# A change to a kernel

A Trainium2 kernel in Tile for eight cores. Each change is traced through the code before it is run; then its result is given, and at the end why.

## The inputs

From the reference program:

~~~python
D_MODEL = 2048
BATCH = 1
SEQ = 256
DEPTH = 2
CHUNK = 64
QBLOCK = 128
N_MIXERS = 2
N_SB_LAYERS = (DEPTH + 1) // 2
N_ML_LAYERS = DEPTH // 2
EPS = 1e-6
SB_HEADS = 16
SB_HEAD_DIM = D_MODEL // SB_HEADS
SB_WIDTH = SB_HEADS * SB_HEAD_DIM
ML_HEADS = 8
ML_QK_DIM = (D_MODEL // 2) // ML_HEADS
ML_V_DIM = D_MODEL // ML_HEADS
ML_QK_WIDTH = ML_HEADS * ML_QK_DIM
ML_V_WIDTH = ML_HEADS * ML_V_DIM
ML_IN_WIDTH = 2 * ML_QK_WIDTH + 2 * ML_V_WIDTH + 2 * ML_HEADS
N_GROUPS = 4
EXPERTS_PER_GROUP = 8
N_EXPERTS = N_GROUPS * EXPERTS_PER_GROUP
TOP_K = 2
EXPERT_FF = D_MODEL // 8
kernel_name = "hybrid_stickbreaking_mlstm_hmoe"
_drawn_inputs = setup_float32
def setup_float32(seed: int = 0) -> dict:
    key = jax.random.key(0)
    ks = jax.random.split(key, 20)
    f32 = jnp.float32
    nrm = lambda k, shape, scale: jax.random.normal(k, shape, f32) * scale
    x = nrm(ks[0], (BATCH, SEQ, D_MODEL), 1.0)
    norm_mix = 1.0 + nrm(ks[1], (DEPTH, D_MODEL), 0.01)
    norm_ffn = 1.0 + nrm(ks[2], (DEPTH, D_MODEL), 0.01)
    norm_final = 1.0 + nrm(ks[3], (D_MODEL,), 0.01)
    sb_w_in = nrm(ks[4], (N_SB_LAYERS, D_MODEL, 3 * SB_WIDTH), D_MODEL ** -0.5)
    sb_w_out = nrm(ks[5], (N_SB_LAYERS, SB_WIDTH, D_MODEL), SB_WIDTH ** -0.5)
    ml_w_in = nrm(ks[6], (N_ML_LAYERS, D_MODEL, ML_IN_WIDTH), D_MODEL ** -0.5)
    ml_b_i = nrm(ks[7], (N_ML_LAYERS, ML_HEADS), 0.1)
    ml_b_f = jnp.linspace(3.0, 6.0, ML_HEADS, dtype=f32)[None, :] + nrm(ks[8], (N_ML_LAYERS, ML_HEADS), 0.1)
    ml_g_head = 1.0 + nrm(ks[9], (N_ML_LAYERS, ML_V_WIDTH), 0.01)
    ml_w_out = nrm(ks[10], (N_ML_LAYERS, ML_V_WIDTH, D_MODEL), ML_V_WIDTH ** -0.5)
    moe_w_group = nrm(ks[11], (DEPTH, D_MODEL, N_GROUPS), D_MODEL ** -0.5)
    moe_b_group = nrm(ks[12], (DEPTH, N_GROUPS), 0.01)
    moe_w_expert = nrm(ks[13], (DEPTH, D_MODEL, N_EXPERTS), D_MODEL ** -0.5)
    moe_b_expert = nrm(ks[14], (DEPTH, N_EXPERTS), 0.01)
    moe_w1 = nrm(ks[15], (DEPTH, N_EXPERTS, D_MODEL, EXPERT_FF), D_MODEL ** -0.5)
    moe_w3 = nrm(ks[16], (DEPTH, N_EXPERTS, D_MODEL, EXPERT_FF), D_MODEL ** -0.5)
    moe_w2 = nrm(ks[17], (DEPTH, N_EXPERTS, EXPERT_FF, D_MODEL), EXPERT_FF ** -0.5)
    return {"x": x, "norm_mix": norm_mix, "norm_ffn": norm_ffn, "norm_final": norm_final,
            "sb_w_in": sb_w_in, "sb_w_out": sb_w_out,
            "ml_w_in": ml_w_in, "ml_b_i": ml_b_i, "ml_b_f": ml_b_f, "ml_g_head": ml_g_head,
            "ml_w_out": ml_w_out,
            "moe_w_group": moe_w_group, "moe_b_group": moe_b_group,
            "moe_w_expert": moe_w_expert, "moe_b_expert": moe_b_expert,
            "moe_w1": moe_w1, "moe_w3": moe_w3, "moe_w2": moe_w2}
def setup_float32(seed=0):
    import zlib
    import numpy as np
    out = dict(_drawn_inputs(seed))
    spreads = {}
    factors = {'norm_final': 34.599,
     'ml_b_i': 64.0,
     'ml_g_head': 13.208,
     'moe_b_group': 2.768,
     'moe_b_expert': 2.706}
    for name, (base, spread) in spreads.items():
        noise = np.random.default_rng([zlib.crc32(name.encode()), seed]).standard_normal(out[name].shape)
        drawn = base * np.exp(spread * noise) if base else spread * noise
        out[name] = __import__('jax').numpy.asarray(drawn.astype(out[name].dtype))
    for name, factor in factors.items():
        out[name] = (out[name] * factor).astype(out[name].dtype)
    return out
def setup_inputs():
    return {k: jnp.asarray(v).astype(jnp.bfloat16) for k, v in setup_float32(0).items()}
~~~

## The kernel

This version passes the check below. Parts that the changes do not touch are left out, as marked.

~~~python
from concourse import mybir
import concourse.bass as bass
from concourse.libnrt import PhysicalAddress, get_dma_mask_from_physical
BF = mybir.dt.bfloat16
F32 = mybir.dt.float32
I32 = mybir.dt.int32
AF = mybir.ActivationFunctionType
ALU = mybir.AluOpType
AX = mybir.AxisListType
GROUPS = [list(range(8))]
EPS = 1e-6
D = 2048
INFLIGHT = 0.875
CAP = 32
def input_shard_spec():
    c = ("core_a", "core_b", "hbm")
    return {
        "sb_w_out": (None, None, c),
        "ml_w_out": (None, None, c),
        "moe_w1": (None, c, None, None),
        "moe_w3": (None, c, None, None),
        "moe_w2": (None, c, None, None),
        "moe_w_group": (None, c, None),
        "moe_w_expert": (None, c, None),
    }
def kernel(tc, ins, outs):
    nc = tc.nc
    with ExitStack() as es:
        es.enter_context(nc.allow_low_precision(reason="bf16 operands"))
        _body(tc, nc, ins, outs, es)
from contextlib import ExitStack
def _body(tc, nc, ins, outs, es):
    consts = es.enter_context(tc.sbuf_pool(name="consts", bufs=1))
    wp = es.enter_context(tc.sbuf_pool(name="wp", bufs=1))
    act = es.enter_context(tc.sbuf_pool(name="act", bufs=1))
    tmp = es.enter_context(tc.sbuf_pool(name="tmp", bufs=1))
    pp = es.enter_context(tc.psum_pool(name="pp", bufs=5))
    ps = es.enter_context(tc.psum_pool(name="ps", bufs=3))
    spid = nc.sync.partition_id()
    vpid = nc.vector.partition_id()
    def big(dt=F32):
        return pp.tile([128, 512 if dt == F32 else 1024], dt, name="big", tag="big")
    def small(dt=F32):
        return ps.tile([128, 512 if dt == F32 else 1024], dt, name="small", tag="small")
    def exchange(*items):
        with tc.collective(replica_groups=GROUPS, shared_outs=[i[0] for i in items], sems=len(items)) as cc:
            ns = [cc.remote_dma_broadcast_einops(o, i, remote_sem=r, sizes={"p": 16} if "h" in pat else None, **{kind: pat}) for (o, i, kind, pat), r in zip(items, cc.sems)]
            for it, r, n in zip(items, cc.sems, ns):
                cc.wait_inc(r, n, acquire=[it[0]])
    NOSYNC = mybir.DependencyInfo(mybir.DependencyClass.NoSync, mybir.DependencyReason.SCHED_ONLY)
    SYNC = mybir.DependencyInfo(mybir.DependencyClass.Sync, mybir.DependencyReason.DATA)
    LNEXP = "natural_log_exp_and_others"
    def lnexp_after(prev):
        p = nc.scalar.preload_act_table_set(LNEXP)
        if prev is not None:
            tc.add_manual_dep(p.ins, prev.ins.name, NOSYNC, reason="table order")
    chain = []
    def wdma(out, in_, mb=0.25, free=False):
        halves = [(out, in_)]
        if not free:
            n = out.shape[1] // 2
            mb /= 2
            halves = [(out[:, :n], in_[:, :n]), (out[:, n:], in_[:, n:])]
        for o, i in halves:
            d = nc.sync.dma_start(out=o, in_=i)
            left = (INFLIGHT if sum(c[1] for c in chain) > 6 else 1.0) - mb
            if not free:
                for p, pmb in reversed(chain):
                    left -= pmb
                    if left < -0.01:
                        tc.add_manual_dep(d.ins, p.ins.name, SYNC, reason="dma pacing")
                        break
            chain.append((d, mb))
    vec0 = consts.tile([32, 128], BF, name="vec0")
    nc.scalar.dma_start(out=vec0[:], in_=ins["norm_mix"].rearrange("l (j p) -> (l j) p", p=128))
    x_in = ins["x"][0]
    xn = act.tile([128, 2, D], BF, name="xn", tag="xn")
    xv = x_in.rearrange("(a p) d -> p a d", p=128)
    for h in range(2):
        wdma(xn[:, :, 1024 * h : 1024 * h + 1024], xv[:, :, 1024 * h : 1024 * h + 1024], 0.5, True)
    vecs = consts.tile([64, 128], BF, name="vecs")
    nc.scalar.dma_start(out=vecs[0:32, :], in_=ins["norm_ffn"].rearrange("l (j p) -> (l j) p", p=128))
    nc.scalar.dma_start(out=vecs[32:48, :], in_=ins["norm_final"].rearrange("(j p) -> j p", p=128))
    nc.scalar.dma_start(out=vecs[48:64, :], in_=ins["ml_g_head"][0].rearrange("(j p) -> j p", p=128))
    xown = act.tile([128, 2, 256], BF, name="xown")
    wq = wp.tile([128, 16, 768], BF, name="wq", tag="wq")
    wqs = ins["sb_w_in"][0].rearrange("(j p) c -> p j c", p=128)
    for s in range(3):
        for h in range(2):
            wdma(wq[:, 8 * h : 8 * h + 8, 256 * s : 256 * s + 256], wqs[:, 8 * h : 8 * h + 8, bass.ds(spid * 256 + 2048 * s, 256)], 0.5, True)
    gfb = consts.tile([128, 256], BF, name="gfb")
    wo = []
    def load_wo(i):
        w = ins["sb_w_out" if i == 0 else "ml_w_out"][0].rearrange("(j p) c -> p j c", p=128)
        wo.append(wp.tile([128, 16, 256], BF, name=f"wo{i}", tag="wo"))
        for h in range(4):
            wdma(wo[i][:, 4 * h : 4 * h + 4, :], w[:, 4 * h : 4 * h + 4, :])
    def load_moe(l):
        w13 = [wp.tile([128, 4, 4, 512], BF, name=f"w13_{q}") for q in range(4)]
        w2 = [wp.tile([128, 8, 512], BF, name=f"w2_{q}") for q in range(4)]
        for q in range(4):
            for u, nm in enumerate(("moe_w1", "moe_w3")):
                for e in range(4):
                    wdma(
                        w13[q][:, e, :, 256 * u : 256 * u + 256],
                        ins[nm][l, e, 512 * q : 512 * q + 512, :].rearrange("(j p) f -> p j f", p=128),
                    )
        for e in range(4):
            for q in range(4):
                wdma(w2[q][:, 2 * e : 2 * e + 2, :], ins["moe_w2"][l, e, :, 512 * q : 512 * q + 512].rearrange("(a p) d -> p a d", p=128))
        return w13, w2
    wifb = consts.tile([128, 2, 16], BF, name="wifb")
    nc.sync.dma_start(out=wifb[:], in_=ins["ml_w_in"][0][bass.ds(spid * 256, 256), 6144:6160].rearrange("(a p) c -> p a c", p=128))
    row = consts.tile([1, 344], BF, name="row")
    nc.sync.dma_start(out=row[:, 88:344], in_=ins["norm_final"][bass.ds(spid * 256, 256)].rearrange("(o c) -> o c", o=1))
    load_wo(0)
    moe_w = load_moe(0)
    wm = wp.tile([128, 16, 768], BF, name="wm", tag="wq")
    wms = ins["ml_w_in"][0].rearrange("(j p) c -> p j c", p=128)
    for h in range(4):
        hs = slice(4 * h, 4 * h + 4)
        wdma(wm[:, hs, 0:256], wms[:, hs, bass.ds(spid * 128 + spid % 2 * 896, 256)])
    for u in range(2):
        for h in range(4):
            hs = slice(4 * h, 4 * h + 4)
            wdma(wm[:, hs, 256 + 256 * u : 512 + 256 * u], wms[:, hs, bass.ds(spid * 256 + 2048 + 2048 * u, 256)])
    lnexp_after(None)
    identf = consts.tile([128, 128], F32, name="identf")
    nc.gpsimd.memset(identf[:], 0.0)
    nc.gpsimd.affine_select(out=identf[:], in_=identf[:], pattern=[[-1, 128]], compare_op=ALU.not_equal, fill=1.0, base=0, channel_multiplier=1)
    ident = consts.tile([128, 128], BF, name="ident")
    nc.vector.tensor_copy(ident[:], identf[:])
    gT = consts.tile([128, 6, 16], F32, name="gT")
    onesb = consts.tile([128, 128], BF, name="onesb")
    nc.vector.memset(onesb[:], 1.0)
    mbias = consts.tile([128, 128], BF, name="mbias")
    nc.gpsimd.memset(mbias[:], 0.0)
    nc.gpsimd.affine_select(out=mbias[:], in_=mbias[:], pattern=[[1, 128]], compare_op=ALU.is_gt, fill=-1e30, base=0, channel_multiplier=-1)
    uincl = consts.tile([128, 128], F32, name="uincl")
    nc.gpsimd.memset(uincl[:], 1.0)
    nc.gpsimd.affine_select(out=uincl[:], in_=uincl[:], pattern=[[1, 128]], compare_op=ALU.is_ge, fill=0.0, base=0, channel_multiplier=-1)
    nrev = consts.tile([128, 128], F32, name="nrev")
    nc.gpsimd.memset(nrev[:], -1.0)
    nc.gpsimd.affine_select(out=nrev[:], in_=nrev[:], pattern=[[-1, 128]], compare_op=ALU.is_ge, fill=0.0, base=0, channel_multiplier=1)
    epsb = consts.tile([128, 1], F32, name="epsb")
    nc.vector.memset(epsb[:], EPS)
    onesf = consts.tile([128, 128], F32, name="onesf")
    nc.vector.memset(onesf[:], 1.0)
    nonesf = consts.tile([128, 128], F32, name="nonesf")
    nc.vector.memset(nonesf[:], -1.0)
    oneb = consts.tile([128, 1], BF, name="oneb")
    nc.vector.memset(oneb[:], 1.0)
    ustr = consts.tile([128, 128], BF, name="ustr")
    nc.gpsimd.memset(ustr[:], 1.0)
    nc.gpsimd.affine_select(out=ustr[:], in_=ustr[:], pattern=[[1, 128]], compare_op=ALU.is_gt, fill=0.0, base=0, channel_multiplier=-1)
    iota1 = consts.tile([128, 32], BF, name="iota1")
    nc.gpsimd.iota(iota1[:], pattern=[[1, 32]], base=1, channel_multiplier=0, allow_small_or_imprecise_dtypes=True)
    rep = consts.tile([32, 4, 8, 16], BF, name="rep")
    nc.gpsimd.memset(rep[:], 0.0)
    nc.gpsimd.affine_select(out=rep[:], in_=rep[:], pattern=[[-1, 4], [-4, 8], [0, 16]], compare_op=ALU.not_equal, fill=1.0, base=0, channel_multiplier=1)
    sl_i = consts.tile([128, 1], I32, name="sl_i")
    nc.gpsimd.iota(sl_i[:], pattern=[[0, 1]], base=0, channel_multiplier=1)
    nc.vector.tensor_single_scalar(sl_i[:], sl_i[:], 15, op=ALU.bitwise_and)
    sidl = consts.tile([128, 2], F32, name="sidl")
    for h in range(2):
        nc.vector.tensor_scalar(sidl[:, h : h + 1], sl_i[:], 1.0 + 16 * h, None, ALU.add)
    cbias = consts.tile([128, 128], BF, name="cbias")
    nc.gpsimd.memset(cbias[:], 0.0)
    nc.gpsimd.affine_select(out=cbias[:], in_=cbias[:], pattern=[[1, 128]], compare_op=ALU.is_ge, fill=1e30, base=0, channel_multiplier=-1)
    wrb = consts.tile([128, 2, 2, 36], BF, name="wrb")
# ... lines 171 to 178 left out
    rbb = consts.tile([128, 2, 36], BF, name="rbb")
    mlb = consts.tile([128, 2, 8], BF, name="mlb")
    def rstd_of(ssq, n, name):
        v = tmp.tile([128, 2], F32, name="rv")
        nc.scalar.activation(v[:], ssq, AF.Ln, scale=1.0 / n, bias=epsb[:])
        r = act.tile([128, 2], F32, name=name)
        nc.scalar.activation(r[:], v[:], AF.Exp, scale=-0.5)
        return r
    E = mybir.EngineType
    es.enter_context(tc.manual_schedule(engines={E.PE, E.DVE, E.Activation}))
    mm = lambda o, l, r, st=False: nc.tensor.matmul(o, lhsT=l, rhs=r, start=st, stop=True, skip_group_check=True)
    def warm(n, after=None):
        pt = small()
        for i in range(n):
            d = nc.tensor.matmul(pt[:].rearrange("p (a b) -> p a b", a=4), lhsT=ident[:], rhs=onesb[:].unsqueeze(1).to_broadcast([128, 4, 128]), start=True, stop=True)
            if after is not None and i == 0:
                tc.add_manual_dep(d.ins, after.ins.name, SYNC, reason="clock")
    def gains(dst, v, n):
        pt = small(BF)
        nc.tensor.transpose(pt[:, 0:n], v[:], ident[0:n, 0:n])
        nc.vector.tensor_copy(dst, pt[:, 0:n].rearrange("p (a b) -> p a b", b=16))
    warm(6)
    gains(gT[:, 0:2, :], vec0, 32)
    ssq0 = act.tile([128, 2, 2], F32, name="ssq0")
    junk = act.tile([128, 1024], BF, name="junk", tag="C")
    hT = act.tile([128, 16, 256], BF, name="hT")
    lo = act.tile([128, 16, 256], BF, name="lo", tag="lo")
    tps = []
    for q in range(4):
# ... lines 208 to 212 left out
        if q % 2 == 0:
            nc.vector.tensor_tensor(hT[:, 4 * q : 4 * q + 4, :], tp[:].rearrange("p (k t) -> p k t", k=4), gT[:, 0, 4 * q : 4 * q + 4].unsqueeze(2).to_broadcast([128, 4, 256]), ALU.mult)
        else:
            for k in range(4):
                nc.scalar.activation(hT[:, 4 * q + k, :], tp[:, 256 * k : 256 * k + 256], AF.Copy, scale=gT[:, 0, 4 * q + k : 4 * q + k + 1])
    for h in range(2):
        for a in range(2):
            nc.scalar.activation(junk[:], xn[:, a, 1024 * h : 1024 * h + 1024], AF.Square, accum_out=ssq0[:, a, h : h + 1])
    for j in range(16):
        nc.vector.scalar_tensor_tensor(lo[:, j, :], tps[j // 4][:, 256 * (j % 4) : 256 * (j % 4) + 256], gT[:, 0, j : j + 1], hT[:, j, :], ALU.mult, ALU.subtract)
    ss0 = act.tile([128, 2], F32, name="ss0")
    nc.vector.tensor_tensor(ss0[:], ssq0[:, :, 0], ssq0[:, :, 1], ALU.add)
    rs0 = rstd_of(ss0[:], D, "rs0")
    rB = act.tile([128, 1, 256], F32, name="rB", tag="pay")
    def proj_t(pt, s, half):
        for h in range(2):
            for j in range(8 * half, 8 * half + 8):
                nc.tensor.matmul(pt[:, 256 * h : 256 * h + 256], lhsT=wq[:, j, 256 * s + 128 * h : 256 * s + 128 * h + 128], rhs=hT[:, j, :], start=(j + h == 0), stop=(j == 15), skip_group_check=True)
    qT = act.tile([128, 2, 256], BF, name="qT")
    kT = act.tile([128, 2, 256], BF, name="kT")
# ... lines 233 to 245 left out
    vN = act.tile([128, 2, 256], F32, name="vN", tag="n2")
    pv0 = [big(), None]
    def proj_v0(a, u):
        for j in range(16):
            nc.tensor.matmul(pv0[a][:, 0:256], lhsT=(hT, lo)[u][:, j, 128 * a : 128 * a + 128], rhs=wq[:, j, 512:768], start=(u + j == 0), stop=(u + j == 16))
    proj_v0(0, 0)
    gains(gT[:, 2:6, :], vecs, 64)
# ... lines 253 to 262 left out
    for h in range(2):
        az = act.tile([128, 384], F32, name=f"az{h}", tag=("gB", "x2T")[h])
        nc.scalar.activation(az[:], zs[h][:, 0:384], AF.Abs)
        nc.scalar.activation(az[:], az[:], AF.Exp, scale=-1.0)
        nc.scalar.activation(az[:], az[:], AF.Ln, bias=1.0)
        sp = act.tile([128, 384], F32, name=f"sp{h}", tag=("xg", "r1")[h])
        nc.vector.scalar_tensor_tensor(sp[:], zs[h][:, 0:384], 0.0, az[:], ALU.max, ALU.add)
        sps.append(sp)
    nc.scalar.activation(vN[:, 0, :], pv0[0][:, 0:256], AF.Copy, scale=rs0[:, 0:1])
    gown = consts.tile([128, 6, 2], F32, name="gown")
    nc.vector.tensor_copy(gown[:], gT[:, :, bass.ds(vpid * 2, 2)])
    nc.vector.tensor_copy(xown[:], xn[:, :, bass.ds(vpid * 256, 256)])
    def suffix(h):
        z, sp = zs[h], sps[h]
        mm(z[:, 0:256], nrev[:], sp[:, 0:256])
        mm(z[:, 128:256], nonesf[:], sp[:, 256:384])
        mm(z[:, 256:384], nrev[:], sp[:, 256:384])
        A = act.tile([128, 384], F32, name=f"A{h}", tag=("gB", "x2T")[h])
        nc.scalar.activation(A[:], z[:, 0:384], AF.Exp)
        return A
    A = [suffix(0)]
# ... lines 284 to 288 left out
    proj_v0(1, 1)
    nc.scalar.activation(vN[:, 1, :], pv0[1][:, 0:256], AF.Copy, scale=rs0[:, 1:2])
    mm(po0[1][:, 0:256], vN[:, 0, 128:256], A[1][:, 0:256], True)
    oT = act.tile([128, 2, 256], BF, name="oT")
# ... lines 293 to 301 left out
    mlbo = consts.tile([128, 2, 1], F32, name="mlbo")
    nc.vector.tensor_copy(mlbo[:], mlb[:, :, bass.ds(vpid, 1)])
    wr = consts.tile([128, 2, 2, 36], F32, name="wr")
    wif = consts.tile([128, 2, 16], F32, name="wif")
    for dt in range(2):
        for l in range(2):
            nc.gpsimd.tensor_scalar(wr[:, l, dt, :], wrb[:, l, dt, :], gown[:, 2 + l, dt : dt + 1], None, ALU.mult)
        nc.gpsimd.tensor_scalar(wif[:, dt, :], wifb[:, dt, :], gown[:, 1, dt : dt + 1], None, ALU.mult)
    def out_proj(l, oT, px):
        gdiag = act.tile([128, 2, 128], F32, name="gdiag")
        for dt in range(2):
            nc.gpsimd.tensor_scalar(gdiag[:, dt, :], identf[:], gown[:, 2 + l, dt : dt + 1], None, ALU.mult)
        oall = act.tile([128, 2, 8, 256], BF, name="oall", tag="lo")
        exchange(*[(oall[:, h, :, 128 * a : 128 * a + 128], oT[:, h, 128 * a : 128 * a + 128], "repeat", "R p t -> S p R t") for h in range(2) for a in range(2)])
        warm(12)
        for h in range(2):
# ... lines 318 to 323 left out
    def gates_of(lg, gm, el, m8):
        gd = tmp.tile([128, 2, 4], F32, name="gd")
        nc.vector.tensor_tensor(gd[:], lg[:, :, 0:4], gm[:].to_broadcast([128, 2, 4]), ALU.subtract)
        ge = tmp.tile([128, 2, 4], F32, name="ge")
        nc.scalar.activation(ge[:], gd[:], AF.Exp)
        ed = tmp.tile([128, 2, 32], F32, name="ed")
        e2 = tmp.tile([128, 2, 1], F32, name="e2")
        gs = tmp.tile([128, 2, 1], F32, name="gs")
        nc.vector.tensor_tensor(ed[:], el[:], m8[:, :, 0:1].to_broadcast([128, 2, 32]), ALU.subtract)
        nc.vector.tensor_tensor(e2[:], m8[:, :, 1:2], m8[:, :, 0:1], ALU.subtract)
        nc.vector.tensor_reduce(gs[:], ge[:], AX.X, ALU.add)
        nc.scalar.activation(ed[:], ed[:], AF.Exp)
        nc.scalar.activation(e2[:], e2[:], AF.Exp)
        dn = tmp.tile([128, 2, 1], F32, name="dn")
        nc.vector.scalar_tensor_tensor(dn[:], e2[:], 1.0, gs[:], ALU.add, ALU.mult)
        nc.vector.reciprocal(dn[:], dn[:])
        gates = act.tile([128, 2, 32], F32, name="gates")
        nc.vector.tensor_tensor(gates[:], ed[:], dn[:].to_broadcast([128, 2, 32]), ALU.mult)
        return gates
    def router(l, px, gdiag, xT, w13, w2):
        sq = act.tile([128, 2, 256], BF, name="sq")
# ... lines 345 to 356 left out
        payL = act.tile([128, 74], F32, name="payL")
        nc.vector.tensor_copy(payL[:], pst[:, 0:74])
        recL = act.tile([128, 8, 74], F32, name="recL")
        exchange((recL[:], payL[:], "repeat", "R p f -> S p R f"))
        for a in range(2):
            for dt in range(2):
                mm(pn[a][:, 128 * dt : 128 * dt + 128], xT[:, dt, 128 * a : 128 * a + 128], gdiag[:, dt, :], dt == 0)
        warm(5)
        ssm = act.tile([128, 2], F32, name="ssm")
        nc.vector.tensor_reduce(ssm[:], recL[:].rearrange("p r (a c) -> p a c r", a=2)[:, :, 36, :], AX.X, ALU.add)
        st = act.tile([128, 2, 37], F32, name="st")
        got = nc.vector.tensor_reduce(st[:].rearrange("p a b -> p (a b)"), recL[:].rearrange("p r c -> p c r"), AX.X, ALU.add)
        warm(6, got)
        rs = rstd_of(ssm[:], D, "rs_moe")
        pay = act.tile([128, 2, 256], BF, name="pay", tag="pay")
        for a in range(2):
            nc.scalar.activation(pay[:, a, :], pn[a][:, 0:256], AF.Copy, scale=rs[:, a : a + 1])
        lg = act.tile([128, 2, 36], F32, name="lg")
        for a in range(2):
            nc.vector.scalar_tensor_tensor(lg[:, a, :], st[:, a, 0:36], rs[:, a : a + 1], rbb[:, l, :], ALU.mult, ALU.add)
        gm = tmp.tile([128, 2, 1], F32, name="gm")
        nc.vector.tensor_reduce(gm[:], lg[:, :, 0:4], AX.X, ALU.max)
        msk = tmp.tile([128, 2, 4], F32, name="msk")
        nc.vector.tensor_tensor(msk[:], lg[:, :, 0:4], gm[:].to_broadcast([128, 2, 4]), ALU.is_lt)
        el = act.tile([128, 2, 32], F32, name="el")
        for a in range(2):
            nc.vector.scalar_tensor_tensor(
                el[:, a, :].rearrange("p (g e) -> p g e", g=4), msk[:, a, :].unsqueeze(2).to_broadcast([128, 4, 8]), -1e30,
                lg[:, a, 4:36].rearrange("p (g e) -> p g e", g=4), ALU.mult, ALU.add)
        m8 = tmp.tile([128, 2, 8], F32, name="m8")
        for a in range(2):
            nc.vector.max(m8[:, a, :], el[:, a, :])
        sel = act.tile([128, 2, 32], BF, name="sel")
# ... lines 390 to 395 left out
        pm1 = act.tile([128, 2, 32], BF, name="pm1")
        nc.vector.scalar_tensor_tensor(pm1[:], ppos[:, 0:64].rearrange("p (a e) -> p a e", a=2), 1.0, sel[:], ALU.add, ALU.mult)
        ptp = small(BF)
        for a in range(2):
# ... lines 400 to 403 left out
        pmT = act.tile([32, 256], BF, name="pmT")
        nc.scalar.activation(pmT[:], ptp[0:32, 0:256], AF.Copy)
        S = act.tile([128, 2, 32, 32], BF, name="S", tag="hT")
        for c, a in ((1, 1), (0, 0), (0, 1), (1, 0)):
            eng, op = (nc.gpsimd, ALU.subtract) if c * a else (nc.vector, ALU.is_equal)
            eng.tensor_tensor(S[:, a, 16 * c : 16 * c + 16], iota1[:].unsqueeze(1).to_broadcast([128, 16, 32]), pm1[:, a, 16 * c : 16 * c + 16].unsqueeze(2).to_broadcast([128, 16, 32]), op)
        cnt = act.tile([1, 1], I32, name="cnt")
        nc.vector.tensor_reduce(cnt[:], pcnt[0:1, 0:32], AX.X, ALU.max)
        nc.vector.tensor_scalar(S[:, 1, 16:32], S[:, 1, 16:32], 0.0, None, ALU.is_equal)
        xd = act.tile([128, 2, 8, 128], BF, name="xd", tag="lo")
        xt = act.tile([128, 2, 8, 128], BF, name="xt", tag="xn")
        for c in range(2):
# ... lines 416 to 420 left out
            nc.vector.tensor_copy(xd[:, 1, 4 * c : 4 * c + 4].rearrange("p r s -> p (r s)"), pts[1][:])
        exchange(*[(xt[:, dt], xd[:, dt], "rearrange", "R p S c -> S p R c") for dt in range(2)])
        _, cv = nc.values_load_multi_w_load_instructions(cnt[:], min_val=0, max_val=256, skip_runtime_bounds_check_because="a count of 0/1 entries over 256 tokens")
        with tc.If(cv[0] > CAP):
            overflow(xT, pay, gates_of(lg, gm, el, m8), pm1, w13, w2)
        prep = []
        for e2 in range(2):
            pt = small() if e2 == 0 else big()
            for e in range(2):
                nc.tensor.matmul(pt[:, 256 * e : 256 * e + 256], lhsT=rep[:, 2 * e2 + e].rearrange("p r s -> p (r s)"), rhs=pmT[:], start=True, stop=True)
            prep.append(pt)
        warm(1)
        sc = act.tile([128, 2, 4, 256], BF, name="sc", tag="sc")
        for e2 in range(2):
            for h in range(2):
                nc.vector.tensor_scalar(sc[:, h, 2 * e2 : 2 * e2 + 2, :].rearrange("p a b -> p (a b)"), prep[e2][:], sidl[:, h : h + 1], None, ALU.is_equal)
        gates = gates_of(lg, gm, el, m8)
        nc.scalar.preload_act_table_set("silu_and_others")
        Sg = act.tile([128, 2, 4, 32], BF, name="Sg")
        for a in range(2):
            nc.vector.tensor_tensor(Sg[:, a], S[:, a, bass.ds(vpid * 4, 4)], gates[:, a, bass.ds(vpid * 4, 4)].unsqueeze(2).to_broadcast([128, 4, 32]), ALU.mult)
        return Sg, sc, xt
    def moe(l, px, gdiag, xT, w13, w2, while_waiting, while_sent):
# ... lines 444 to 449 left out
        si = tmp.tile([128, 256], F32, name="si")
        hid = act.tile([128, 256], BF, name="hid")
        hidT = act.tile([128, 2, 128], BF, name="hidT")
# ... lines 453 to 459 left out
        gsl = act.tile([128, 1], F32, name="gsl")
# ... lines 461 to 467 left out
        par = act.tile([128, 8, 256], BF, name="par", tag="C")
        parf = par[:].rearrange("p a b -> p (a b)")
        prec = act.tile([128, 6, 256], BF, name="prec")
        precl = act.tile([128, 2, 256], BF, name="precl", tag="xown")
        def evac(i, p, col, pt, w):
            if i % 2:
                nc.scalar.activation(parf[p, col : col + w], pt[p, 0:w], AF.Copy, scale=gsl[p, :])
            else:
                nc.vector.tensor_scalar(parf[p, col : col + w], pt[p, 0:w], gsl[p, :], None, ALU.mult)
        p3, p1 = slice(0, 96), slice(96, 128)
        for dc in range(4):
# ... lines 479 to 483 left out
        def last(pt, f, col, w):
            nc.tensor.matmul(pt[p1, 0:w], lhsT=hidT[:, f, 96:128], rhs=w2[col // 512][:, 6 + f, col % 512 : col % 512 + w], start=(f == 0), stop=(f == 1), tile_position=(0, 96))
# ... lines 486 to 496 left out
        pat = "R (h p) S c -> S (R p) h c"
        exchange((prec[:], par[p3], "rearrange", pat), (precl[:], par[p1], "rearrange", pat))
        slots = [prec[:, q] if q < 6 else precl[:, q - 6] for q in range(8)], [sc[:, q % 2, q // 2] for q in range(8)]
        while_sent(*slots)
        wake = tmp.tile([1, 1], F32, name="wake")
        lnexp_after(nc.scalar.activation(wake[:], xT[0:1, 0, 0:1], AF.Square))
        return slots
    def overflow(xT, pay, gates, pm1, w13, w2):
        gov = act.tile([128, 2, 4], F32, name="gov")
        nc.vector.tensor_scalar(gov[:], pm1[:, :, bass.ds(vpid * 4, 4)], CAP + 0.5, None, ALU.is_gt)
        nc.vector.tensor_tensor(gov[:], gov[:], gates[:, :, bass.ds(vpid * 4, 4)], ALU.mult)
        rec = wp.tile([128, 8, 512], BF, name="rec", tag="wo")
        exchange((rec[:], pay[:].rearrange("p a c -> p (a c)"), "repeat", "R p f -> S p R f"))
        xf = act.tile([128, 16, 256], BF, name="xf", tag="lo")
        with tc.For_i(0, 8, 1) as j2:
            pt = small()
            for k in range(2):
# ... lines 514 to 516 left out
        fpar = act.tile([128, 2, 8, 256], BF, name="fpar", tag="lo")
        fh = act.tile([128, 2, 4, 256], BF, name="fh", tag="C")
        with tc.For_i(0, 4, 1) as e:
            for a in range(2):
# ... lines 521 to 523 left out
                sf = tmp.tile([128, 256], F32, name="si")
                nc.scalar.activation(sf[:], pt[:, 0:256], AF.Silu)
                hf = tmp.tile([128, 256], F32, name="jn")
                nc.vector.tensor_tensor(hf[:], pt[:, 256:512], sf[:], ALU.mult)
                hb = tmp.tile([128, 256], BF, name="hb")
                nc.vector.tensor_scalar(hb[:], hf[:], gov[:, a, bass.ds(e, 1)], None, ALU.mult)
                pq = small(BF)
                for f in range(2):
                    nc.tensor.transpose(pq[:, 128 * f : 128 * f + 128], hb[:, 128 * f : 128 * f + 128], ident[:])
                nc.vector.tensor_copy(fh[:, a, bass.ds(e, 1), :].rearrange("p o c -> p (o c)"), pq[:, 0:256])
        with tc.For_i(0, 2, 1) as a:
            for dc in range(4):
                pt = small()
# ... lines 537 to 539 left out
        frec = wp.tile([128, 2, 8, 256], BF, name="frec", tag="wo")
        exchange(*[(frec[:, a], fpar[:, a], "rearrange", "R p S c -> S p R c") for a in range(2)])
        fs = act.tile([128, 512], F32, name="fs", tag="gB")
        for a in range(2):
            nc.vector.tensor_reduce(fs[:, 256 * a : 256 * a + 256], frec[:, a].rearrange("p r c -> p c r"), AX.X, ALU.add)
        for dt in range(2):
            pt = small()
            for a in range(2):
                nc.tensor.transpose(pt[:, 128 * a : 128 * a + 128], fs[:, 256 * a + 128 * dt : 256 * a + 128 * dt + 128], identf[:])
            nc.vector.tensor_tensor(xT[:, dt, :], xT[:, dt, :], pt[:, 0:256], ALU.add)
    px = [big(), big()]
    for dt in range(2):
# ... lines 552 to 554 left out
    x1T = act.tile([128, 2, 256], F32, name="x1T", tag="r1")
    pc = []
    def combine0(prec, sc, qs):
        for dt in range(2):
            for q in qs:
                mm(pc[dt][:, 0:256], prec[q][:, 128 * dt : 128 * dt + 128], sc[q], q == 0)
    def sent0(prec, sc):
        warm(4)
        pc.extend([big(), big()])
        combine0(prec, sc, range(6))
        warm(2)
    prec, sc = moe(0, px, gdiag, x1T, *moe_w, lambda: None, sent0)
    load_wo(1)
    moe_w = load_moe(1)
    x2T = act.tile([128, 2, 256], F32, name="x2T", tag="x2T")
    payA = act.tile([128, 256], BF, name="payA")
    payB = act.tile([128, 256], BF, name="payB")
    payG = act.tile([128, 8, 2, 3], F32, name="payG")
    pays = [payA[:], payB[:]]
    sq = act.tile([128, 2, 256], BF, name="sq")
    pts = []
    combine0(prec, sc, range(6, 8))
    for dt in range(2):
        pt = pc[dt]
        nc.vector.tensor_tensor(x2T[:, dt, :], x1T[:, dt, :], pt[:, 0:256], ALU.add)
        nc.scalar.activation(pays[dt], x2T[:, dt, :], AF.Copy, scale=gown[:, 1, dt : dt + 1])
        nc.vector.tensor_tensor(sq[:, dt, :], x2T[:, dt, :], x2T[:, dt, :], ALU.mult)
    pss = small()
# ... lines 583 to 588 left out
    for a in range(2):
        nc.vector.tensor_copy(payG[:, :, a, 0:2], pssv[:, a, 0:16].rearrange("p (g h) -> p h g", g=2))
    nc.vector.tensor_copy(payG[:, :, :, 2], pssv[:, :, 16].unsqueeze(1).to_broadcast([128, 8, 2]))
    recA = act.tile([128, 8, 256], BF, name="recA", tag="xn")
    recB = act.tile([128, 8, 256], BF, name="recB", tag="hT")
    recG = act.tile([128, 8, 6], F32, name="recG")
    pair = act.tile([128, 2, 256], BF, name="pair", tag="kT")
    snd, rq = pair[:, 0, :], pair[:, 1, :]
    block = ExitStack()
    cc = block.enter_context(tc.collective(replica_groups=GROUPS, shared_outs=[recA[:], recB[:], recG[:], rq], sems=4))
    cc.remote_dma_broadcast_einops(recA[:], payA[:], remote_sem=cc.sems[0], repeat="R p f -> S p R f")
    cc.remote_dma_broadcast_einops(recG[:], payG[:].rearrange("p h a c -> p h (a c)"), remote_sem=cc.sems[1], rearrange="R p S c -> S p R c")
    cc.remote_dma_broadcast_einops(recB[:], payB[:], remote_sem=cc.sems[2], repeat="R p f -> S p R f")
    for o, r in zip((recA, recG, recB), cc.sems):
        cc.wait_inc(r, 16, acquire=[o[:]])
    xg1 = lambda j: recA[:, j // 2, :] if j % 2 == 0 else recB[:, j // 2, :]
    pqk = big()
    pv = big()
    po = [big(), big()]
    mm1 = lambda o, l, r, j, first: nc.tensor.matmul(o, lhsT=l, rhs=r, start=first, stop=(j == 15), skip_group_check=True)
    def proj_qk(u, js):
        for j in js:
            mm1(pqk[:, 256 * u : 256 * u + 256], wm[:, j, 128 * u : 128 * u + 128], xg1(j), j, j + u == 0)
    def proj_v(a, js):
        for j in js:
            mm1(pv[:, 256 * a : 256 * a + 256], xg1(j)[:, 128 * a : 128 * a + 128], wm[:, j, 256:512], j, j + a == 0)
    def proj_o(a, js):
        for j in js:
            mm1(po[a][:, 0:256], xg1(j)[:, 128 * a : 128 * a + 128], wm[:, j, 512:768], j, j == 0)
# ... lines 618 to 624 left out
    st1 = act.tile([128, 2, 3], F32, name="st1")
    nc.vector.tensor_reduce(st1[:].rearrange("p a c -> p (a c)"), recG[:].rearrange("p r c -> p c r"), AX.X, ALU.add)
    rs1 = rstd_of(st1[:, :, 2], D, "rs1")
    ifv = act.tile([128, 2, 2], F32, name="ifv")
    for a in range(2):
        nc.vector.scalar_tensor_tensor(ifv[:, a, :], st1[:, a, 0:2], rs1[:, a : a + 1], mlbo[:].rearrange("p g o -> p (g o)"), ALU.mult, ALU.add)
    lf = act.tile([128, 2], F32, name="lf")
    af = tmp.tile([128, 2], F32, name="af")
    nc.scalar.activation(af[:], ifv[:, :, 1], AF.Abs)
    nc.scalar.activation(af[:], af[:], AF.Exp, scale=-1.0)
    nc.scalar.activation(af[:], af[:], AF.Ln, bias=1.0)
    rsk = act.tile([128, 2], F32, name="rsk")
    nc.vector.tensor_scalar(rsk[:], rs1[:], 128.0**-0.5, None, ALU.mult)
    ir1 = act.tile([128, 2], F32, name="ir1")
    nc.vector.reciprocal(ir1[:], rs1[:])
    nc.vector.scalar_tensor_tensor(lf[:], ifv[:, :, 1], 0.0, af[:], ALU.min, ALU.subtract)
    qk = act.tile([128, 2, 256], BF, name="qk", tag="qT")
    mine, other = vpid % 2, (vpid + 1) % 2
    nc.vector.tensor_copy(snd, pqk[:, bass.ds(other * 256, 256)])
    nc.vector.tensor_copy(qk[:, bass.ds(mine, 1), :].rearrange("p o t -> p (o t)"), pqk[:, bass.ds(mine * 256, 256)])
    for arm in tc.SwitchCoreId([E.Pool], n=128):
        peer = PhysicalAddress.from_phys(arm.pa.phys ^ 1)
        cc.remote_dma(rq, snd, remote_sem=cc.sems[3], pid=peer.pnc, routing_id=peer.rid, dma_engine_mask=get_dma_mask_from_physical(arm.pa.phys, peer.phys))
    cc.wait_inc(cc.sems[3], 16, acquire=[rq])
    block.close()
    pb = small()
    nc.tensor.matmul(pb[:, 0:1], lhsT=uincl[:], rhs=lf[:, 0:1], start=True, stop=True)
    nc.tensor.matmul(pb[:, 1:2], lhsT=uincl[:], rhs=lf[:, 1:2], start=True, stop=False)
    nc.tensor.matmul(pb[:, 1:2], lhsT=onesf[:], rhs=lf[:, 0:1], start=False, stop=True)
    proj_v(1, ev[:4])
    proj_v(0, od[:4])
    bc = act.tile([128, 2], F32, name="bc")
    nc.vector.tensor_copy(bc[:], pb[:, 0:2])
    ac = act.tile([128, 2], F32, name="ac")
    nc.vector.tensor_tensor(ac[:], ifv[:, :, 0], bc[:], ALU.subtract)
    par_ = small()
    for a in range(2):
        nc.tensor.matmul(par_[0:1, 128 * a : 128 * a + 128], lhsT=ac[:, a : a + 1], rhs=identf[:], start=True, stop=True)
    arow = act.tile([1, 256], F32, name="arow")
    nc.vector.tensor_copy(arow[:], par_[0:1, 0:256])
    mrow = act.tile([1, 256], F32, name="mrow")
    nc.vector.tensor_tensor_scan(mrow[:], arow[:], arow[:], 0.0, ALU.max, ALU.max)
    proj_v(1, od[:4])
    proj_v(0, ev[4:])
    proj_v(0, od[4:])
    nc.vector.tensor_copy(qk[:, bass.ds(other, 1), :].rearrange("p o t -> p (o t)"), rq)
    pkq = big()
    mm(pkq[:, 0:256], qk[:, 1, 0:128], qk[:, 0, :], True)
    mm(pkq[:, 256:384], qk[:, 1, 128:256], qk[:, 0, 128:256])
    pm = small()
    mm(pm[:, 0:256], onesf[0:1, :], mrow[:], True)
    mm(pm[:, 256:384], onesf[0:1, :], mrow[:, 128:256])
    mm(pm[:, 0:128], ident[:], cbias[:])
    mm(pm[:, 256:384], ident[:], cbias[:])
    for a in range(2):
        mm(pm[:, 384 + a : 385 + a], mrow[:, 128 * a : 128 * a + 128], onesf[0:1, 0:1])
    proj_v(1, ev[4:])
    proj_v(1, od[4:])
    ex = act.tile([128, 384], F32, name="ex", tag="hid")
    nc.scalar.activation(ex[:, 0:256], pm[:, 0:256], AF.Exp, scale=-1.0, bias=ac[:, 0:1])
    nc.scalar.activation(ex[:, 256:384], pm[:, 256:384], AF.Exp, scale=-1.0, bias=ac[:, 1:2])
    emm = act.tile([128, 2], F32, name="emm")
    nc.vector.tensor_tensor(emm[:], bc[:], pm[:, 384:386], ALU.add)
    nc.scalar.activation(emm[:], emm[:], AF.Exp, scale=-1.0)
    WT = act.tile([128, 384], BF, name="WT")
    nc.vector.scalar_tensor_tensor(WT[:, 0:256], pkq[:, 0:256], rsk[:, 0:1], ex[:, 0:256], ALU.mult, ALU.mult)
    nc.vector.scalar_tensor_tensor(WT[:, 256:384], pkq[:, 256:384], rsk[:, 1:2], ex[:, 256:384], ALU.mult, ALU.mult)
    vx = act.tile([128, 2, 256], BF, name="vx")
    for a in range(2):
        nc.scalar.activation(vx[:, a, :], pv[:, 256 * a : 256 * a + 256], AF.Copy, scale=rs1[:, a : a + 1])
    proj_o(0, ev)
    proj_o(0, od)
    so = act.tile([128, 2, 256], F32, name="so", tag="gB")
    def clamp(a):
        nc.vector.tensor_scalar(so[:, a, :], po[a][:, 0:256], rs1[:, a : a + 1], -80.0, ALU.mult, ALU.max)
    def soexp(a):
        nc.scalar.activation(so[:, a, :], so[:, a, :], AF.Exp, scale=-1.0)
    def soln(a):
        nc.scalar.activation(so[:, a, :], so[:, a, :], AF.Ln, bias=1.0)
    pden = small()
    mm(pden[:, 0:1], WT[:, 0:128], oneb[:], True)
    mm(pden[:, 1:2], WT[:, 128:256], oneb[:])
    mm(pden[:, 1:2], WT[:, 256:384], oneb[:])
    pn = [small(), small()]
    mm(pn[0][:, 0:256], WT[:, 0:128], vx[:, 0, :], True)
    mm(pn[1][:, 0:256], WT[:, 128:256], vx[:, 0, :], True)
    mm(pn[1][:, 0:256], WT[:, 256:384], vx[:, 1, :])
    proj_o(1, ev)
    proj_o(1, od)
    clamp(0)
    nc.vector.tensor_tensor(emm[:], emm[:], ir1[:], ALU.mult)
    soexp(0)
    cd = act.tile([128, 2], F32, name="cd")
    nc.scalar.activation(cd[:], pden[:, 0:2], AF.Abs)
    nc.vector.tensor_tensor(cd[:], cd[:], emm[:], ALU.max)
    nc.vector.reciprocal(cd[:], cd[:])
    cd2 = act.tile([128, 2], F32, name="cd2")
    nc.vector.scalar_tensor_tensor(cd2[:], cd[:], 1.0 / 256, cd[:], ALU.mult, ALU.mult)
    soln(0)
    ssn = tmp.tile([128, 2], F32, name="ssn")
    jn = tmp.tile([128, 256], F32, name="jn")
    nc.scalar.activation(jn[:], pn[0][:, 0:256], AF.Square, accum_out=ssn[:, 0:1])
    soexp(0)
    nc.scalar.activation(jn[:], pn[1][:, 0:256], AF.Square, accum_out=ssn[:, 1:2])
    lcd = act.tile([128, 2], F32, name="lcd")
    nc.scalar.activation(lcd[:], cd[:], AF.Ln)
    nc.vector.tensor_tensor(ssn[:], ssn[:], cd2[:], ALU.mult)
    nc.scalar.activation(ssn[:], ssn[:], AF.Ln, bias=epsb[:])
    for a in range(2):
        nc.scalar.activation(ssn[:, a : a + 1], ssn[:, a : a + 1], AF.Exp, scale=-0.5, bias=lcd[:, a : a + 1])
    clamp(1)
    soexp(1)
    soln(1)
    soexp(1)
    og = act.tile([128, 2, 256], BF, name="og", tag="kT")
    for a in range(2):
        nc.vector.scalar_tensor_tensor(og[:, a, :], pn[a][:, 0:256], ssn[:, a : a + 1], so[:, a, :], ALU.mult, ALU.mult)
    px = [big(), big()]
    for dt in range(2):
        mm(px[dt][:, 0:256], identf[:], x2T[:, dt, :], True)
    tp = [small(BF), small(BF)]
    oT1 = act.tile([128, 2, 256], BF, name="oT")
    for a in range(2):
        for et in range(2):
            nc.tensor.transpose(tp[et][:, 128 * a : 128 * a + 128], og[:, a, 128 * et : 128 * et + 128], ident[:])
    nc.vector.tensor_scalar(oT1[:, 0, :], tp[0][:, 0:256], gown[:, 5, 0:1], None, ALU.mult)
    nc.scalar.activation(oT1[:, 1, :], tp[1][:, 0:256], AF.Copy, scale=gown[:, 5, 1:2])
    gdiag = out_proj(1, oT1, px)
    x3T = act.tile([128, 2, 256], F32, name="x3T", tag="r1")
    p4 = []
    def combine1(prec, sc, qs):
        for a in range(2):
            for q in qs:
                mm(p4[a][:, 0:256], sc[q][:, 128 * a : 128 * a + 128], prec[q])
    def residual():
        p4.extend([big() for a in range(2)])
        for a in range(2):
            for dt in range(2):
                mm(p4[a][:, 128 * dt : 128 * dt + 128], x3T[:, dt, 128 * a : 128 * a + 128], identf[:], dt == 0)
    def sent1(prec, sc):
        combine1(prec, sc, range(6))
    prec, sc = moe(1, px, gdiag, x3T, *moe_w, residual, sent1)
    payf = [act.tile([128, 256], BF, name=f"payf{a}") for a in range(2)]
    recf = act.tile([128, 2, 8, 256], BF, name="recf", tag="hT")
    ssf = act.tile([128, 2, 1], F32, name="ssf")
    rsf = act.tile([128, 2, 8, 1], F32, name="rsf")
    jf = [act.tile([128, 256], BF, name=f"jf{a}", tag=("hid", "kT")[a]) for a in range(2)]
    combine1(prec, sc, range(6, 8))
    square = lambda a: nc.scalar.activation(jf[a][:], p4[a][:, 0:256], AF.Square, accum_out=ssf[:, a, :])
    weigh = lambda a: nc.vector.tensor_tensor(payf[a][:], p4[a][:, 0:256], gfb[:], ALU.mult)
    for a in range(2):
        square(a)
        weigh(1 - a)
    ag = "R p f -> S p R f"
    exchange(*[i for a in range(2) for i in ((rsf[:, a], ssf[:, a], "repeat", ag), (recf[:, 1 - a], payf[1 - a][:], "repeat", ag))])
    ov = outs[0][0].rearrange("(a p) d -> p a d", p=128)
    ob = act.tile([128, 2, 8, 256], BF, name="ob", tag="xn")
    v = [tmp.tile([128, 1], F32, name=f"vf{a}") for a in range(2)]
    for a in range(2):
        nc.vector.tensor_reduce(v[a][:], rsf[:, a], AX.XY, ALU.add)
        nc.scalar.activation(v[a][:], v[a][:], AF.Ln, scale=1.0 / D, bias=epsb[:])
        nc.scalar.activation(v[a][:], v[a][:], AF.Exp, scale=-0.5)
    for a in (1, 0):
        for lo_, n in ((0, 2), (2, 2), (4, 4)) if a == 1 else ((0, 4), (4, 4)):
            nc.vector.tensor_scalar(ob[:, a, lo_ : lo_ + n], recf[:, a, lo_ : lo_ + n], v[a][:], None, ALU.mult)
            nc.sync.dma_start(out=ov[:, a, 256 * lo_ : 256 * (lo_ + n)], in_=ob[:, a, lo_ : lo_ + n].rearrange("p r c -> p (r c)"))
~~~

## The check

Each version is built for the chip and then run in the instruction-level simulator with its race detector on. The run must end, and the outputs must be finite and agree with the reference within bounds. A version can fail by a data race, a semaphore race, a deadlock, NaN or inf, wrong values, a read of memory that it has not written, or a refusal by the build. The simulator fills memory that was never written with NaN and refuses most reads of bytes that still belong to an earlier tile. Tile gives a tile its slot at its first write; tiles of one tag take their slots in the order in which the code first writes them, while other ready work may be reordered; a deadlock over slots is found when the kernel is built.

## Change 1, to the kernel above

~~~diff
--- before.py
+++ after.py
@@ -1,6 +1,6 @@
 from concourse import mybir
 import concourse.bass as bass
-from concourse.libnrt import PhysicalAddress, get_dma_mask_from_physical
+from concourse.libnrt import PhysicalAddress, get_dma_mask_from_physical, logical_to_physical_core_id
 BF = mybir.dt.bfloat16
 F32 = mybir.dt.float32
 I32 = mybir.dt.int32
@@ -765,7 +765,7 @@
         combine1(prec, sc, range(6))
     prec, sc = moe(1, px, gdiag, x3T, *moe_w, residual, sent1)
     payf = [act.tile([128, 256], BF, name=f"payf{a}") for a in range(2)]
-    recf = act.tile([128, 2, 8, 256], BF, name="recf", tag="hT")
+    recf = [act.tile([128, 7, 256], BF, name=f"recf{a}", tag=("hT", "lo")[a]) for a in range(2)]
     ssf = act.tile([128, 2, 1], F32, name="ssf")
     rsf = act.tile([128, 2, 8, 1], F32, name="rsf")
     jf = [act.tile([128, 256], BF, name=f"jf{a}", tag=("hid", "kT")[a]) for a in range(2)]
@@ -774,9 +774,22 @@
     weigh = lambda a: nc.vector.tensor_tensor(payf[a][:], p4[a][:, 0:256], gfb[:], ALU.mult)
     for a in range(2):
         square(a)
-        weigh(1 - a)
-    ag = "R p f -> S p R f"
-    exchange(*[i for a in range(2) for i in ((rsf[:, a], ssf[:, a], "repeat", ag), (recf[:, 1 - a], payf[1 - a][:], "repeat", ag))])
+        weigh(a)
+    with tc.collective(replica_groups=GROUPS, shared_outs=[rsf[:], recf[0][:], recf[1][:]], sems=4) as cc:
+        for a in range(2):
+            n = cc.remote_dma_broadcast_einops(rsf[:, a], ssf[:, a], remote_sem=cc.sems[a], repeat="R p f -> S p R f")
+        for a in range(2):
+            cc.wait_inc(cc.sems[a], n, acquire=[rsf[:, a]])
+        for arm in tc.SwitchCoreId([E.Pool], n=256):
+            me, node = arm.logical % 8, arm.node_id_4
+            phys = [logical_to_physical_core_id(arm.logical - me + r, node) for r in range(8)]
+            masks = [get_dma_mask_from_physical(p, phys[0]) for p in phys]
+            root = PhysicalAddress.from_phys(phys[0], node_id=node)
+            for a in range(2):
+                if me:
+                    cc.remote_dma(recf[a][:, me - 1], payf[a][:], remote_sem=cc.sems[2 + a], pid=root.pnc, routing_id=root.rid, dma_engine_mask=masks[me])
+                else:
+                    cc.wait_inc(cc.sems[2 + a], sum(m.bit_count() for m in masks[1:]), acquire=[recf[a][:]])
     ov = outs[0][0].rearrange("(a p) d -> p a d", p=128)
     ob = act.tile([128, 2, 8, 256], BF, name="ob", tag="xn")
     v = [tmp.tile([128, 1], F32, name=f"vf{a}") for a in range(2)]
@@ -784,7 +797,8 @@
         nc.vector.tensor_reduce(v[a][:], rsf[:, a], AX.XY, ALU.add)
         nc.scalar.activation(v[a][:], v[a][:], AF.Ln, scale=1.0 / D, bias=epsb[:])
         nc.scalar.activation(v[a][:], v[a][:], AF.Exp, scale=-0.5)
-    for a in (1, 0):
-        for lo_, n in ((0, 2), (2, 2), (4, 4)) if a == 1 else ((0, 4), (4, 4)):
-            nc.vector.tensor_scalar(ob[:, a, lo_ : lo_ + n], recf[:, a, lo_ : lo_ + n], v[a][:], None, ALU.mult)
+    for a in range(2):
+        for lo_, n in (0, 1), (1, 3), (4, 4):
+            got = recf[a][:, lo_ - 1 : lo_ - 1 + n] if lo_ else payf[a][:].unsqueeze(1)
+            nc.vector.tensor_scalar(ob[:, a, lo_ : lo_ + n], got, v[a][:], None, ALU.mult)
             nc.sync.dma_start(out=ov[:, a, 256 * lo_ : 256 * (lo_ + n)], in_=ob[:, a, lo_ : lo_ + n].rearrange("p r c -> p (r c)"))
~~~

### Trace

1. The hunks, in order.
- Import: adds `logical_to_physical_core_id`.
- `recf`: one `[128, 2, 8, 256]` tile in tag "hT" becomes two `[128, 7, 256]` tiles, in tags "hT" and "lo".
- Send: `weigh(1 - a)` becomes `weigh(a)`. The `exchange` becomes a hand-written collective with four semaphores: two broadcasts of `ssf`, then a Pool switch with 256 arms that sends `payf` to one core.
- Tail: the loop runs a = 0, 1 with pieces (0,1), (1,3), (4,4). Piece 0 comes from `payf[a]`, the others from `recf[a]`.

2. Space and tag order. Each new `recf` tile is 7*256*2 = 3584 B per partition. The "hT" slot already holds `hT` at 16*256*2 = 8192 B, and "lo" holds `lo` at 8192 B, so neither slot grows. In "lo" the earlier users are `oall`, `xd` and, inside the `If`, `xf` and `fpar`. All are written before the end of layer 1, and their readers precede the tail. `oall` feeds the out-projection, and `xd` is sent before `xt` is used. No slot is held by a tile that waits for `recf`, so no cycle appears here.

3. PSUM: does `square(a)` beside `weigh(a)` collide? `square(0)` on ScalarE and `weigh(0)` on VectorE now both read `p4[0]`, one bank, in the same round. The Trainium skill's PSUM page says that reads by two engines of the same bank and quadrant also collide. Here both accesses are tracked reads of the same tile, and Tile orders any same-bank pair of two engines within a tensor. Time is lost, not correctness. `weigh` has one PSUM input, `p4[a]`, and one SBUF input, `gfb`, which is legal for VectorE.

4. Semaphores 0 and 1. `cc.remote_dma_broadcast_einops(rsf[:, a], ssf[:, a], remote_sem=cc.sems[a], ...)` returns n for both values of a, with equal shapes and patterns. `cc.wait_inc(cc.sems[a], n, acquire=[rsf[:, a]])` waits on a separate semaphore per half. Eight senders reach each core, so every core gets all eight partial sums of squares. No two streams share a semaphore.

5. Semaphores 2 and 3, run by hand.
- me = 0: no send. For a = 0 it waits on sems[2] for the bit counts of masks[1] to masks[7], then for a = 1 on sems[3] for the same sum.
- me = 1: sends `payf[0]` to `recf[0][:, 0]` and `payf[1]` to `recf[1][:, 0]`, with masks[1].
- me = 4: slot 3, masks[4].
- me = 7: slot 6, masks[7].

The sender's mask and the root's sum come from the same expression, `get_dma_mask_from_physical(p, phys[0])`. The printed pair transfer waits for 16 with a mask for a neighbour, which leaves open whether increments follow the mask's bits. The Trainium skill does say that each participating engine posts +1; in the printed broadcasts eight senders meet a wait of 16, two each. A sum over the masks agrees with a count per engine. For the pair, 16 follows if that mask has 16 bits, which cannot be read here. A residual hang risk stays open.

6. Can a sender overwrite the root's slots too early? The destination is core 0's "hT" and "lo" memory. Both `recf` tiles are in `shared_outs`, so the collective covers them. Every Pool stream also passes both `rsf` waits first, and those need the root's own broadcast from inside this collective. So the root has entered before any `payf` lands. Slots 0 to 6 are disjoint between senders, and `payf` is not rewritten afterwards. No race follows.

7. Root side of the tail. For lo_ = 0 it reads `payf[a][:].unsqueeze(1)`, shape [128, 1, 256], its own columns 0 to 255. For (1,3) it reads `recf[a][:, 0:3]`, from cores 1 to 3. For (4,4) it reads `recf[a][:, 3:7]`, from cores 4 to 7. Column bounds are 256*1 to 1024 and 1024 to 2048, so all 2048 columns are covered in order. `payf` is BF in SBUF, legal for VectorE. On core 0 the values agree with the old output.

8. Other cores. Who writes `recf` on core 1 before it is read? The only writes to `recf` are `cc.remote_dma(recf[a][:, me - 1], ..., pid=root.pnc, routing_id=root.rid, ...)`, and the target is always `phys[0]`. On core 1 the address `recf[0][:, 0]` names the root's memory. Its own `recf[0]` and `recf[1]` receive nothing, and neither do those of cores 2 to 7.

9. Is the read guarded by core? The loop `for a in range(2): for lo_, n in (0, 1), (1, 3), (4, 4)` stands outside the `SwitchCoreId` block, which covers only `E.Pool`. VectorE on every core therefore executes `nc.vector.tensor_scalar(ob[:, a, lo_ : lo_ + n], got, v[a][:], ...)`. On core 1 with a = 0, lo_ = 1, `got` is `recf[0][:, 0:3]`. Those bytes last held a tile of tag "hT", such as layer 1's `S`. For a = 1, `recf[1]` lies over `xd` or a later "lo" tile. Nothing was written under the name `recf` on this core.

10. What the read meets. The check refuses most reads of bytes that still belong to an earlier tile. If being listed in `shared_outs` counts as taking the bytes over, the read might be allowed, and then core 1 stores stale columns and puts its own `payf` in columns 0 to 255. That would matter only if that core's output is compared, which no printed line decides. The old code gave every core all eight slices, so this question did not arise.

11. Build rules. `arm.node_id_4`, `n=256` and `node_id=node` are new uses, and the printed code neither confirms nor denies them. The left-out lines, partly in `moe` and `router`, hold nothing the tail needs beyond p4.

12. Weighing. The root's path closes on coverage, slots and ordering. The open fault is the unguarded read of `recf` on seven cores whose copy no instruction fills. It is certain on every schedule if those cores are held to the read rule. Next rank wrong values on those cores, then the count of increments on sems[2]. The forecast is a refused read of memory not written under its own tile. A pass remains possible if only the root's data is judged and `shared_outs` counts as a claim.

Verdict before the run: it reads memory that it has not written, or goes out of bounds (chance of passing: 39 in 100).

### Result

The version read memory that it had not written, or went out of bounds.

~~~text
concourse.bass_interp.WorkerFailure: Worker process crashed during simulation: 2 (exit code 1), 3 (exit code 1), 4 (exit code 1), 5 (exit code 1), 7 (exit code 1), 8 (exit code 1)
Worker 2 raised RuntimeError: Attempt to read data for sbuf tensor recf0_2333 (id: 231) accessed memory that's potentially conflicting with
- S_1910 (line 406, id: 188)
(The other workers' errors are in this exception's `raised`, and on stderr.)
~~~

## Why change 1 failed

Another version passed the same check. Against the failing version:

~~~diff
--- before.py
+++ after.py
@@ -36,6 +36,7 @@
     tmp = es.enter_context(tc.sbuf_pool(name="tmp", bufs=1))
     pp = es.enter_context(tc.psum_pool(name="pp", bufs=5))
     ps = es.enter_context(tc.psum_pool(name="ps", bufs=3))
+    pid = nc.partition_id()
     spid = nc.sync.partition_id()
     vpid = nc.vector.partition_id()
     def big(dt=F32):
@@ -793,12 +794,13 @@
     ov = outs[0][0].rearrange("(a p) d -> p a d", p=128)
     ob = act.tile([128, 2, 8, 256], BF, name="ob", tag="xn")
     v = [tmp.tile([128, 1], F32, name=f"vf{a}") for a in range(2)]
-    for a in range(2):
-        nc.vector.tensor_reduce(v[a][:], rsf[:, a], AX.XY, ALU.add)
-        nc.scalar.activation(v[a][:], v[a][:], AF.Ln, scale=1.0 / D, bias=epsb[:])
-        nc.scalar.activation(v[a][:], v[a][:], AF.Exp, scale=-0.5)
-    for a in range(2):
-        for lo_, n in (0, 1), (1, 3), (4, 4):
-            got = recf[a][:, lo_ - 1 : lo_ - 1 + n] if lo_ else payf[a][:].unsqueeze(1)
-            nc.vector.tensor_scalar(ob[:, a, lo_ : lo_ + n], got, v[a][:], None, ALU.mult)
-            nc.sync.dma_start(out=ov[:, a, 256 * lo_ : 256 * (lo_ + n)], in_=ob[:, a, lo_ : lo_ + n].rearrange("p r c -> p (r c)"))
+    with tc.If(pid == 0):
+        for a in range(2):
+            nc.vector.tensor_reduce(v[a][:], rsf[:, a], AX.XY, ALU.add)
+            nc.scalar.activation(v[a][:], v[a][:], AF.Ln, scale=1.0 / D, bias=epsb[:])
+            nc.scalar.activation(v[a][:], v[a][:], AF.Exp, scale=-0.5)
+        for a in range(2):
+            for lo_, n in (0, 1), (1, 3), (4, 4):
+                got = recf[a][:, lo_ - 1 : lo_ - 1 + n] if lo_ else payf[a][:].unsqueeze(1)
+                nc.vector.tensor_scalar(ob[:, a, lo_ : lo_ + n], got, v[a][:], None, ALU.mult)
+                nc.sync.dma_start(out=ov[:, a, 256 * lo_ : 256 * (lo_ + n)], in_=ob[:, a, lo_ : lo_ + n].rearrange("p r c -> p (r c)"))
~~~

The rule comes from the check and the message: most reads of bytes that still belong to an earlier tile are refused. `recf[a]` has one writer, `cc.remote_dma(recf[a][:, me - 1], payf[a][:], ..., pid=root.pnc, ...)`, executed only where `me` is nonzero and always aimed at `phys[0]`. Cores 1 to 7 send into the root, and nothing fills their own `recf`. The tail is unguarded, so their VectorE still runs `nc.vector.tensor_scalar(...)` on `recf[0][:, 0:3]`. That tile takes the "hT" slot, last held by layer 1's `S`; the message names exactly `recf0` against `S`. The wait does not help: outside the root's arm the join merely pads the count, and a count writes no bytes.

In the starting kernel the same tail read was safe because `exchange` pushed all eight slices to every core by "repeat".

`pid = nc.partition_id()` and `with tc.If(pid == 0):` confine the tail to the core that receives. The stale reads are gone, not hidden; the other cores now store no result.

On a chip those seven cores would read old bytes and store wrong columns into their `outs`. Whether those stores spoil a result anybody uses is not printed, so harm is unclear. Not run on a chip.

The trace in hindsight. The forecast was right. Steps 8 and 9 decided it: the only target is `phys[0]`, and the reading loop stands outside the switch. Step 9 also named the tile, `S`, that the message prints.

Step 6 is false in "Every Pool stream also passes both `rsf` waits first": here `cc.wait_inc` without `block_collective=True` executes nothing and holds no later `payf` send, so those waits do not show that the root has entered. Step 11 is too wide in "nothing the tail needs beyond p4": `weigh` also reads `gfb` into `payf`, and no printed line writes `gfb`, so left-out lines must fill it.

The result settles step 10's doubt: listing in `shared_outs` did not let worker 2 read the bytes. The passing version keeps the masks, the summed count and the new arguments, so the hang doubt of step 5 and the build doubt of step 11 did not bite there in the simulator. Step 10's wrong values were not run.

To carry over. When an all-to-all push is replaced by sends to one core, list every reader of the receive buffer on every core and check that each stands under a guard for the core that is filled; `shared_outs` and a declared wait write no bytes.
